# A change to a kernel

A Trainium2 kernel in raw Bass. Each change is traced through the code before it is run; then its result is given, and at the end why.

## The inputs

From the reference program:

~~~python
D_MODEL = 1024
BATCH = 1
SEQ = 512
DEPTH = 1
PLE_DIM = 256
M_HEADS = 4
M_HEAD_DIM = 128
M_WIDTH = M_HEADS * M_HEAD_DIM
M_CHUNK = 64
A_HEADS = 8
A_KV_GROUPS = 2
A_HEAD_DIM = 64
A_WIDTH = A_HEADS * A_HEAD_DIM
KV_WIDTH = A_KV_GROUPS * A_HEAD_DIM
CMP_BLOCK = 32
CMP_STRIDE = 16
CMP_HIDDEN = 128
SEL_BLOCK = 64
N_SELECT = 16
WINDOW = 512
A_Q_BLOCK = 32
ALIBI_MAX = 8.0
MIX_WIDTH = M_WIDTH + A_WIDTH
IN_WIDTH = 4 * M_WIDTH + 2 * M_HEADS + A_WIDTH + 6 * KV_WIDTH + 3 * A_HEADS
D_FF = 2048
CONV_WIDTH = 3
EPS = 1e-6
NEG = -1e30
BIG = 1e30
DEPTH_2 = 2
GRID_W = 64
N_META = 16
HEAD_DIM = 64
ATTN_HEADS = 8
ATTN_KV_HEADS = 2
ATTN_GROUP = ATTN_HEADS // ATTN_KV_HEADS
ATTN_WIDTH = ATTN_HEADS * HEAD_DIM
ATTN_KV_WIDTH = ATTN_KV_HEADS * HEAD_DIM
NA_HEADS = 8
NA_WIDTH = NA_HEADS * HEAD_DIM
NA_KH_MAX = 8
NA_KW = 16
Q_BLOCK = 128
ROPE_THETA = 10000.0
IN_COLS = ATTN_WIDTH * 2 + ATTN_KV_WIDTH * 2 + NA_WIDTH * 4 + D_MODEL * 2
_drawn_inputs = setup_inputs
def setup_inputs(seed=0):
    out = dict(first_inputs(seed))
    for name, value in second_inputs(seed + 1).items():
        if name != "x":
            out[name + "_2"] = value
    return out
def setup_inputs(seed=0):
    import zlib
    import numpy as np
    out = dict(_drawn_inputs(seed))
    spreads = {}
    factors = {'mlstm_norm_g': 3.014,
     'cmp_pos_k': 8.0,
     'cmp_pos_v': 8.0,
     'conv_b': 6.287,
     'ple_norm_g': 7.346,
     'norm_g_2': 6.982,
     'q_norm_g_2': 8.0,
     'k_norm_g_2': 8.0,
     'na_rpb_2': 8.0}
    for name, (base, spread) in spreads.items():
        noise = np.random.default_rng([zlib.crc32(name.encode()), seed]).standard_normal(out[name].shape)
        drawn = base * np.exp(spread * noise) if base else spread * noise
        out[name] = __import__('jax').numpy.asarray(drawn.astype(out[name].dtype))
    for name, factor in factors.items():
        out[name] = (out[name] * factor).astype(out[name].dtype)
    return out
~~~

## The kernel

This version passes the check below. Parts that the changes do not touch are left out, as marked.

~~~python
import math
from contextlib import ExitStack
import concourse.bass as bass
import numpy as np
from concourse import mybir
F32, F32R, BF16 = mybir.dt.float32, mybir.dt.float32r, mybir.dt.bfloat16
ALU, ACT, AX = mybir.AluOpType, mybir.ActivationFunctionType, mybir.AxisListType
P = 128
S, D = 512, 1024
KT, TT = D // P, S // P
EPS, NEG = 1e-6, -1e30
PLE, FF = 256, 2048
MH, MD = 4, 128
AH, AG, AD = 8, 2, 64
# ... lines 15 to 25 left out
META = 16
# ... lines 27 to 82 left out
    at, out = 0, {}
# ... lines 84 to 87 left out
class Tally:
    def step(self, *operands, **options):
        return self
    matmul = transpose = activation = dma_start = then_inc = wait_ge = memset = step
    tensor_tensor = tensor_scalar = scalar_tensor_tensor = tensor_copy = reciprocal = step
    reduce_max = reduce_sum = tensor_tensor_scan = tensor_tensor_reduce = step
class Queue:
# ... lines 95 to 99 left out
    def wait_ge(self, sem, value):
        if self.passed.get(sem.name, 0) < value:
            self.e.wait_ge(sem, value)
            self.passed[sem.name] = value
    def close(self, stage):
        self.ends[stage] = self.latest
class Signal:
    def __init__(self, sem, queue, step=1, stream=False):
        self.sem, self.queue, self.step, self.stream = sem, queue, step, stream
# ... lines 109 to 111 left out
    def __call__(self, *event):
# ... lines 113 to 118 left out
        return self.sem, self.step
    def at(self, *event):
        return self.sem, self.value[event] if self.counted else self.value.get(event, self.step)
# ... lines 122 to 126 left out
    def at(self, *event):
        for s in self.signals:
            if s.has(*event):
                return s.at(*event)
        assert not self.signals[0].counted, event
        return self.signals[0].at(*event)
# ... lines 133 to 144 left out
def program(nc, A):
    ctx = ExitStack()
    with ctx:
        def semaphore(name):
            return ctx.enter_context(nc.semaphore(name))
        PE, AC, DV, PO, SP = queues = [Queue(e, n) for e, n in (
            (nc.tensor, "pe"), (nc.scalar, "act"), (nc.vector, "dve"), (nc.gpsimd, "pool"), (nc.sync, "sp"))]
        compute = (PE, AC, DV, PO)
        signals, rings = [], []
        def signal(queue, name, **how):
            signals.append(Signal(semaphore(name), queue, **how))
            return signals[-1]
# ... lines 157 to 161 left out
        def fence(queue, stage, of=compute):
            for other in of:
                if other.ends.get(stage):
                    queue.wait_ge(*other.ends[stage])
# ... lines 166 to 184 left out
        UNIT = 2048
        RING, AHEAD = 3, 2
        raw_at = [region(4 * UNIT) for _ in range(RING)]
        raw = [place(f"w_raw{i}", [P, UNIT], F32, raw_at[i])[0] for i in range(RING)]
        wlo = [place(f"w_lo{i}", [P, UNIT], F32R, raw_at[i])[0] for i in range(RING)]
        whi = [fixed(f"w_hi{i}", [P, UNIT], F32R) for i in range(RING)]
# ... lines 191 to 196 left out
        own_pair, own_head = small_consts[:, 6:6 + AH], small_consts[:, 6 + AH:6 + 2 * AH]
# ... lines 198 to 378 left out
        for p_ in range(2):
# ... lines 380 to 384 left out
        for l in range(2):
# ... lines 386 to 393 left out
            first_unit["mixed", l] = len(units)
# ... lines 395 to 398 left out
                plan(A["w_o_na_2"][l, :, :], 0, 4, [(c, c + 256)])
# ... lines 400 to 406 stand in the diff
        evac = Either(evac_a, evac_d, x_added, h_low_d)
        next_unit, unit_end, bank_of = {}, {}, {}
        emptied_with = {("cmp2", n): ("cmp", n) for n in range(2)}
        def unit_landed(u):
            pieces = units[u][0]
            return w_landed[u % RING].at(u, len(pieces) - 1 if pieces[0][0] is not None else 1)
        def unit_view(t, u):
            _, kts, n, _ = units[u]
            return t[u % RING][:, 0:kts * n].rearrange("p (k n) -> p k n", k=kts)
        def pe_unit():
            u = next_unit[PE]
            next_unit[PE] += 1
            if not units[u][3]:
                PE.wait_ge(*unit_landed(u))
                return unit_view(raw, u), None, u
            PE.wait_ge(*w_high.at(u))
            PE.wait_ge(*w_low.at(u))
            return unit_view(whi, u), unit_view(wlo, u), u
        def ac_split():
            u = next_unit[AC]
            next_unit[AC] += 1
            if u < len(units) and units[u][3]:
# ... lines 429 to 442 stand in the diff
                u = next_unit[SP]
                next_unit[SP] += 1
                if u >= RING:
                    SP.wait_ge(*product.at(*unit_end.get(u - RING, ())))
                pieces, kts, n, _ = units[u]
                i = u % RING
                dst = unit_view(raw, u)
                for j, (at, width, src) in enumerate(pieces):
# ... lines 451 to 507 left out
        def ac_copy(dst, src, key, scale=None):
# ... lines 509 to 511 left out
        def dv_copy(dst, src, key, scale=None):
# ... lines 513 to 517 left out
        def ac_features_steps(keys, dsts, n, scale=None):
            for j, key in enumerate(keys):
                if j == len(keys) - 1:
                    ac_split()
                if j % 2 == 0:
                    ac_copy(dest(dsts[j], n), feature_view(bank_of[key], n), key, scale(j) if callable(scale) else scale)
# ... lines 524 to 536 stand in the diff
            for t, (t0, tn) in enumerate(tiles):
                b = pe_bank(dense, *name, t)
                pe_tokens(act, t0, tn, w, 0, cn, bank[0:tn, b, 0:cn]).then_inc(*product(*name, t))
                if t == len(tiles) - 1:
                    unit_end[w[2]] = (*name, t)
                yield
        def ac_tokens_steps(name, tiles, dst_of, func=None, cn=256):
            for t, (t0, tn) in enumerate(tiles):
                if t == len(tiles) - 1:
# ... lines 546 to 551 left out
                elif t % 2 == 0:
                    ac_copy(dst, src, (*name, t))
# ... lines 554 to 567 stand in the diff
                for n, stage_ in enumerate(stages):
                    if 0 <= step - n < len(items):
                        stage_(items[step - n])
        def drain(steps):
            for _ in steps:
                pass
        def all_of(*parts):
            for p_ in parts:
                yield from p_
        def first_steps(steps, n):
            for _ in range(n):
                yield next(steps)
        def filled(items, fill, total, *stages_, apart=False):
# ... lines 581 to 593 left out
            drain(fill)
# ... lines 595 to 602 left out
        ones_set, small_in = signal(PO, "ones_set"), landing("small_in")
# ... lines 604 to 614 left out
        def ac_residual_steps(name, n, squares_free=None, acc_free=None):
            for k in range(KT):
                if k % 2:
                    ac_split()
                if squares_free:
# ... lines 620 to 628 left out
                    else:
                        if k > 2:
# ... lines 631 to 641 stand in the diff
                DV.wait_ge(*squared.at(name, 0))
            else:
                DV.wait_ge(*square_sum.at(name, k - 1))
            DV.e.tensor_tensor(acc[:, 0:n], acc[:, 0:n], sq[k % 2][:, 0:n], ALU.add).then_inc(*square_sum(name, k))
# ... lines 646 to 651 stand in the diff
# ... lines 652 to 658 left out
        def pe_sums(name, n):
            PE.wait_ge(*square_sum.at(name, KT - 1))
            PE.wait_ge(*ones_set.at())
            for t, (t0, tn) in enumerate(tok_tiles(n)):
# ... lines 663 to 689 left out
        def dv_norm(name, gain, n, before=None):
# ... lines 691 to 706 left out
        def ac_norm(name, n, before=None):
# ... lines 708 to 725 left out
        def sp_x_in():
# ... lines 727 to 731 left out
            SP.e.dma_start(prm[:, :], A["params"][:, :]).then_inc(*small_in("params"))
            for name, dst in (("rot", rot[:, :]), ("spread", spread[:, :]), ("qscale", qscale), ("hsel", hsel),
                              ("own_pair", own_pair), ("own_head", own_head)):
                sp_table(name, dst, small_in)
            sp_fetch(3)
        def po_x_in():
# ... lines 738 to 745 stand in the diff
# ... lines 746 to 750 left out
            AC.wait_ge(*small_in.at("own_head"))
            ac_split()
        def pe_x_in():
# ... lines 754 to 764 left out
            PE.wait_ge(*small_in.at("own_head"))
            PE.wait_ge(*x_copied.at(2 * TT - 1))
            pe_row("ln1", S)
        def dv_x_in():
# ... lines 769 to 773 left out
            DV.wait_ge(*small_in.at("own_head"))
            DV.wait_ge(*x_squared.at(TT - 1))
# ... lines 776 to 781 stand in the diff
# ... lines 782 to 787 left out
        cmp_zero, block_made = signal(PO, "cmp_zero"), signal(DV, "block_made")
        hid_a, hid_d, cmp_made = signal(AC, "hid_a"), signal(DV, "hid_d"), signal(PE, "cmp_made")
        v_turned = signal(PE, "v_turned")
        H1 = h_of("ln1")
        tiles1 = [(t * P, P) for t in range(TT)]
        def sp_project1():
# ... lines 794 to 802 left out
            for n, w2 in enumerate(("cmp_k_w2", "cmp_v_w2")):
                for p_ in range(2):
                    SP.e.dma_start(cw2[:, n, p_ * AD:p_ * AD + AD], A[w2][:, :]).then_inc(*cw2_in(n, p_))
# ... lines 806 to 828 left out
        def pe_project1():
            pe_gates()
            for a in range(2):
                drain(pe_features_steps(dense_1, [("mq", 2 * a + j) for j in range(2)], S, H1))
            pe_rows()
            for a in range(2):
                drain(pe_features_steps(dense_1, [("mk", 2 * a + j) for j in range(2)], S, H1))
            for a in range(2):
                drain(pe_tokens_steps(dense_1, ("mv", a), tiles1, H1))
# ... lines 838 to 840 left out
        def ac_project1():
# ... lines 842 to 847 left out
            AC.e.activation(gr["f"], bank[32:32 + MH, b, 0:S], ACT.Identity,
                            bias=param("gate_b", 1, 1, slice(0, MH))).then_inc(*gate_in())
# ... lines 850 to 854 left out
            AC.e.activation(gr["a"], gr["a"], ACT.Ln, bias=ones[0:MH, 0:1]).then_inc(*row_exp("ln"))
            for a in range(2):
                drain(ac_features_steps([("mq", 2 * a + j) for j in range(2)], [mqT[:, 2 * a + j, :] for j in range(2)], S,
# ... lines 858 to 860 left out
            for a in range(2):
                drain(ac_features_steps([("mk", 2 * a + j) for j in range(2)], [mkT[:, 2 * a + j, :] for j in range(2)], S))
# ... lines 863 to 868 stand in the diff
# ... lines 869 to 884 left out
            for a in range(2):
                drain(dv_features_steps([("mq", 2 * a + j) for j in range(2)], [mqT[:, 2 * a + j, :] for j in range(2)], S,
                                        scale=MD ** -0.5))
            DV.wait_ge(*rows_turned.at())
            DV.e.tensor_copy(col4[:, 0:2, :, :].rearrange("p a t h -> p (a t h)"),
                             bank[:, bank_of["rows turned",], 0:2 * TT * MH]).then_inc(*evac_d("rows turned"))
            for a in range(2):
                drain(dv_features_steps([("mk", 2 * a + j) for j in range(2)], [mkT[:, 2 * a + j, :] for j in range(2)], S))
            for a in range(2):
# ... lines 894 to 905 stand in the diff
# ... lines 906 to 912 left out
            for h in range(MH + 1):
                for s in range(TT):
                    if h < MH:
# ... lines 916 to 966 left out
        def dv_mlstm_steps():
# ... lines 968 to 998 left out
            DV.wait_ge(*hm_squared.at(MH * TT - 1))
# ... lines 1000 to 1005 left out
            for t in range(TT):
                g = mo[:, t, :].rearrange("p (h d) -> p h d", h=MH)
                DV.e.scalar_tensor_tensor(g, g, 1.0, hm_v[:, t, :, :], ALU.add, ALU.mult).then_inc(*den_step("gated", t))
# ... lines 1009 to 1022 stand in the diff
                PE.wait_ge(*block_made.at(n))
                b = pe_bank(dense_1, "hid", n, 1)
                for p_ in range(2):
                    w1, _, u = pe_unit()
                    for j in range(16):
                        jj = 16 * p_ + j
                        ins = PE.e.matmul(bank[:, b, 0:2 * NC], w1[:, j, :], block[:, jj, :], start=jj == 0, stop=jj == CB - 1)
                    ins.then_inc(*product("hid", n, p_))
                    unit_end[u] = ("hid", n, p_)
                    if p_ == 0:
# ... lines 1033 to 1045 left out
        def ac_compress_steps():
            for n in range(2):
# ... lines 1048 to 1057 left out
                AC.e.activation(h3, h3, ACT.Tanh, scale=math.sqrt(2 / math.pi)).then_inc(*hid_a(n, "tanh"))
# ... lines 1059 to 1064 stand in the diff
                else:
# ... lines 1066 to 1068 left out
        def dv_compress_steps():
            for n in range(2):
                for j in range(2):
                    DV.wait_ge(*evac.at("kv", j))
                DV.wait_ge(*cmp_zero.at("block"))
# ... lines 1074 to 1076 left out
                for g in range(AG):
                    rows = slice(g * AD, (g + 1) * AD)
                    ins = DV.e.tensor_tensor(block[rows, :, g * NC:(g + 1) * NC], bass_windows(kvT[rows, n, :]),
# ... lines 1080 to 1086 stand in the diff
                DV.e.tensor_tensor(h3, h3, hx, ALU.mult).then_inc(*hid_d(n, "cube"))
                yield
                DV.wait_ge(*hid_a.at(n, "tanh"))
# ... lines 1090 to 1103 stand in the diff
                          compress, compress):
                next(steps)
                yield
            for q in queries:
                drain(q)
        def mo_at(a):
            return lambda t: (mo[:, t, 256 * a:256 * a + 256], lambda x: x)
        def aq_keys(a):
            return [("aq", 2 * a + j) for j in range(2)]
        kv_keys = [("kv", j) for j in range(2)]
        def pe_rest_steps():
# ... lines 1115 to 1117 left out
            compress = pe_compress_steps()
            yield from rest_order(compress, [pe_features_steps(dense_1, aq_keys(a), S, H1) for a in range(2)])
            for n in range(2):
# ... lines 1121 to 1124 left out
                if n == 0:
                    drain(compress)
# ... lines 1127 to 1136 left out
        def ac_rest_steps():
# ... lines 1138 to 1140 left out
            compress = ac_compress_steps()
# ... lines 1142 to 1144 left out
            for n in range(2):
                ac_copy(kvT[:, 2 + n, :], bank[:, bank_of["ksw", n], 0:S], ("ksw", n))
                yield
                if n == 0:
                    drain(compress)
# ... lines 1150 to 1156 left out
                yield
# ... lines 1158 to 1163 stand in the diff
            yield from rest_order(compress, [dv_features_steps(aq_keys(a), [aqT[:, 2 * a + j, :] for j in range(2)], S,
                                                               scale=lambda j, a=a: qscale[:, 2 * a + j:2 * a + j + 1])
                                             for a in range(2)])
            for n in range(2):
# ... lines 1168 to 1189 stand in the diff
                next(rest, None)
            drain(rest)
        def pe_mlstm():
            mlstm_with(pe_mlstm_steps(), pe_rest_steps())
            PE.close("mlstm")
        def ac_mlstm():
            mlstm_with(ac_mlstm_steps(), ac_rest_steps())
            AC.close("mlstm")
        def dv_mlstm():
            mlstm_with(dv_mlstm_steps(), dv_rest_steps())
            DV.close("mlstm")
        def po_mlstm():
            for k in (KT - 3, KT - 2, KT - 1):
                PO.wait_ge(*h_high.at("ln1", k))
# ... lines 1204 to 1210 stand in the diff
        slots_1 = [item for item in items_1 for _ in range(1 if item[1] else 2)]
        slot_1, number_1 = {}, {item: i for i, item in enumerate(items_1)}
        for i, item in enumerate(slots_1):
# ... lines 1214 to 1286 left out
        def pe_nsa_turn(item):
            t, br, h = item
            s, p_ = slot_1[item], pr_s[number_1[item] % 3]
# ... lines 1290 to 1372 left out
        def pe_mlstm_out_steps():
# ... lines 1374 to 1379 left out
            yield from pe_residual_steps(dense_n, "mix m", h_of("m"), 4, S)
        def ac_mlstm_out_steps():
# ... lines 1382 to 1389 left out
            yield from ac_residual_steps("mix m", S)
        def dv_mlstm_out_steps():
# ... lines 1392 to 1405 stand in the diff
            PE.close("nsa")
        def ac_nsa():
            fence(AC, "mlstm")
            filled(items_1, ac_mlstm_out_steps(), 12, ac_nsa_score, ac_nsa_turn, ac_nsa_value, apart=True)
            AC.close("nsa")
        def dv_nsa():
            fence(DV, "mlstm")
            filled(items_1, dv_mlstm_out_steps(), 12, dv_nsa_score, dv_nsa_turn, dv_nsa_value, apart=True)
# ... lines 1414 to 1420 stand in the diff
            fence(PE, "nsa")
# ... lines 1422 to 1429 left out
            drain(pe_residual_steps(dense_4, "ln2", A_in, 4, S))
            PE.close("mix_out")
        def ac_mix_out():
# ... lines 1433 to 1436 left out
            drain(ac_residual_steps("ln2", S, squares_free="ln1"))
            AC.close("mix_out")
        def dv_mix_out():
            fence(DV, "nsa")
            for k in range(4):
                DV.wait_ge(*product.at("a", k))
                DV.wait_ge(*h_high.at("a", k))
                DV.e.tensor_tensor(H_lo[:, 4 + k, 0:S], bank[:, bank_of["a", k], :], H_hi[:, 4 + k, 0:S].bitcast(F32),
# ... lines 1445 to 1453 stand in the diff
        H2 = h_of("ln2")
        def g_of(p_):
            return G_hi, G_lo, lambda k: (g_high.at(KT * p_ + k), g_low.at(KT * p_ + k))
        def gate_key(c):
            return ("gate", c) if c else ("val", c)
        def sp_ffn():
            sp_fetch(first_unit["ffn"] + RING)
            fence(SP, "mix_out")
            SP.e.dma_start(p_rows[:, :, :], A["p"].rearrange("(t q) d -> q t d", q=P)).then_inc(*p_in("p"))
            SP.e.dma_start(meta[:, :], A["meta"][:, :]).then_inc(*p_in("meta"))
            for n, name in enumerate(("na_first", "na_inner", "na_last")):
                sp_table(name, masks[:, n, :], masks_in)
        def pe_ffn():
# ... lines 1467 to 1469 left out
            for p_ in range(2):
# ... lines 1471 to 1479 left out
                drain(pe_residual_steps(dense_4, "ple" if p_ else "half", g_of(p_), KT, S))
        def ac_ffn():
# ... lines 1482 to 1500 left out
            for p_ in range(2):
                pipeline(list(range(KT * p_, KT * p_ + KT)), gate_in, gate_out)
                if p_ == 0:
                    drain(ac_residual_steps("half", S))
                else:
                    drain(ac_residual_steps("ple", S, squares_free="ln2", acc_free=lambda: sums_made.at("ln2")))
        def dv_ffn():
            fence(DV, "mix_out")
            dv_means("ln2", S)
            dv_diag("ln2", S)
            dv_norm("ln2", "ln2", S)
# ... lines 1512 to 1517 stand in the diff
                                          ALU.mult, ALU.add).then_inc(*g_step(c, 1))
# ... lines 1519 to 1535 left out
            for p_ in range(2):
                pipeline(list(range(KT * p_, KT * p_ + KT)), conv_taps, gated)
                drain(dv_residual_steps("ple" if p_ else "half", S, square=p_ == 1))
        def po_ffn():
            fence(PO, "mix_out")
# ... lines 1541 to 1544 left out
            PO.e.tensor_copy(idb[:, :], ident[:, :])
# ... lines 1546 to 1555 stand in the diff
        def pe_project_p(w, ks_):
# ... lines 1557 to 1630 left out
        def dv_ple():
# ... lines 1632 to 1640 left out
            def sum_both(k):
                if k > 0:
# ... lines 1643 to 1647 left out
                    DV.e.tensor_tensor(acc[:, 0:S], acc[:, 0:S], sq[k % 2][:, 0:S], ALU.add)
# ... lines 1649 to 1654 stand in the diff
                DV.wait_ge(*ple_step.at(k))
# ... lines 1656 to 1662 left out
            DV.close("ple")
# ... lines 1664 to 1674 stand in the diff
        def pe_both_norms():
            PE.wait_ge(*g_sum.at(KT - 1))
            PE.wait_ge(*g_sum.at("meta"))
            for n, src in enumerate((acc, acc_g)):
# ... lines 1679 to 1720 left out
        shifted = [(0, 64)] + [(64 + P * t, P) for t in range(3)] + [(S - 64, 64 + META)]
# ... lines 1722 to 1766 left out
        def dv_z_steps(l, half_):
            y = layers[l]
# ... lines 1769 to 1783 stand in the diff
        def kb_keys(l, a):
            return [("kb", l, 2 * a + j) for j in range(2)]
        def vb_at(l, a):
            return lambda t: (layers[l].vb[0:shifted[t][1], t, 256 * a:256 * a + 256], lambda x: x)
        def pe_qkv_b_steps(l):
            act = h_of("norm_" + layers[l].L)
            for keys in (qb_keys, kb_keys):
                for a in range(2):
                    yield from pe_features_steps(dense_l[l], keys(l, a), T2, act)
            for a in range(2):
                yield from pe_tokens_steps(dense_l[l], ("vb", l, a), shifted, act)
        def ac_qkv_b_steps(l):
            y = layers[l]
            for a in range(2):
                yield from ac_features_steps(qb_keys(l, a), [y.qb[:, 2 * a + j, :] for j in range(2)], T2, scale=AD ** -0.5)
            for a in range(2):
                yield from ac_features_steps(kb_keys(l, a), [y.kb[:, 2 * a + j, :] for j in range(2)], T2)
            for a in range(2):
                yield from ac_tokens_steps(("vb", l, a), shifted, vb_at(l, a))
        def dv_qkv_b_steps(l):
            y = layers[l]
            for a in range(2):
                yield from dv_features_steps(qb_keys(l, a), [y.qb[:, 2 * a + j, :] for j in range(2)], T2, scale=AD ** -0.5)
            for a in range(2):
# ... lines 1808 to 1818 stand in the diff
            PE.wait_ge(*q_squared.at(l, r))
            if r == 0:
                for t, (t0, tn) in enumerate(tiles2):
# ... lines 1822 to 1876 left out
        def po_keys(l):
            y = layers[l]
            PO.wait_ge(*k_mean.at(l))
            PO.e.tensor_tensor(y.ks[:, 1, :, :], y.ks[:, 0, :, :], half[:, 0:2 * TT + 2].rearrange("p (t g) -> p t g", g=2),
                               ALU.pow).then_inc(*k_root(l))
# ... lines 1882 to 1932 left out
        def po_queries(l, j):
            y = layers[l]
            if j % 2:
                cols = slice(2 * j - 2, 2 * j + 2)
                PO.wait_ge(*q_mean.at(l, j))
                PO.e.tensor_tensor(y.rs[:, 1, 0:TT, cols], y.rs[:, 0, 0:TT, cols],
                                   half[:, 0:4 * TT].rearrange("p (t x) -> p t x", t=TT), ALU.pow).then_inc(*q_root(l, j))
# ... lines 1940 to 1971 left out
        def ac_qkv(l, fill):
# ... lines 1973 to 2004 left out
            AC.close(("qkv", l))
        def dv_qkv(l, fill):
            y = layers[l]
            fence(DV, ("mixed", 0) if l else "ple")
            if l == 0:
                dv_both_norms()
            else:
# ... lines 2012 to 2021 stand in the diff
            next(fill)
            b = bank_of["vown", l]
            DV.wait_ge(*product.at("vown", l))
            for g in range(2):
                ins = DV.e.tensor_tensor(y.v_own[:, g * 4 * AD:(g + 1) * 4 * AD].rearrange("p (h d) -> p h d", h=4),
                                         bank[:, b, g * AD:(g + 1) * AD].unsqueeze(1).broadcast_to([P, 4, AD]),
# ... lines 2028 to 2034 stand in the diff
            PO.e.memset(y.rs[:, :, :, :], 1.0)
            PO.e.memset(y.k_own[:, :, :], 0.0)
            PO.e.memset(y.q_own[:, :], 0.0)
            PO.e.memset(y.sq_own[:, :], 0.0).then_inc(*own_zero(l))
            if l == 0:
                po_both_norms()
# ... lines 2041 to 2056 stand in the diff
        tile_step = signal(DV, "tile_step")
# ... lines 2058 to 2083 left out
        def dv_meta_probs(l, ph, t, qn, scale=None):
# ... lines 2085 to 2235 left out
        def dv_gqa(l, fill):
# ... lines 2237 to 2270 left out
            z = dv_z_steps(l, 1)
# ... lines 2272 to 2289 stand in the diff
            PE.wait_ge(*g_flip.at(l, n - 2))
# ... lines 2291 to 2379 left out
        def dv_gated_features(l, ph, after):
            y, n = layers[l], layers[l].n_out
            hi, lo = o_parts(l, ph)
            for k in range(4):
# ... lines 2384 to 2396 left out
                if k % 2 == 0:
                    DV.wait_ge(*(evac_d.at("of", l, ph, k) if y.last else of_meta.at(l, ph, k)))
                    DV.wait_ge(*o_high.at(l, o_event(ph), k))
# ... lines 2400 to 2406 stand in the diff
                if k % 2:
# ... lines 2408 to 2414 stand in the diff
        om_turned = signal(PE, "om_turned")
# ... lines 2416 to 2419 left out
        def pe_na(l, fill):
            y = layers[l]
            fence(PE, ("gqa", l))
# ... lines 2423 to 2472 left out
            mix = pe_mixed_steps(l)
# ... lines 2474 to 2489 left out
        def ac_na(l, fill):
# ... lines 2491 to 2527 left out
            mix = ac_mixed_steps(l)
# ... lines 2529 to 2537 left out
        def dv_na(l, fill):
# ... lines 2539 to 2541 left out
            DV.e.tensor_tensor(y.v_own[:, :].rearrange("p (h d) -> p h d", h=NH), bank[:, 6, :].rearrange("p (h d) -> p h d", h=NH),
                               own_head.unsqueeze(2).broadcast_to([P, NH, AD]), ALU.mult).then_inc(*evac_d("vown2", l))
# ... lines 2544 to 2581 left out
            mix = dv_mixed_steps(l)
            filled(items_a, all_of(fill, first_steps(mix, 4)), 6, score, turn, value)
# ... lines 2584 to 2590 left out
            DV.wait_ge(*near_read(l))
# ... lines 2592 to 2605 stand in the diff
        def dense_of(l, n):
            return dense_l[l] if n < 6 else dense_m[l]
        def pe_mixed_steps(l):
            y, n = layers[l], 0
            act_h = h_of("norm_" + y.L)
            for q in range(4):
                for which, (hi, lo) in enumerate(((y.oa_hi, y.oa_lo), (y.ob_hi, y.ob_lo))):
# ... lines 2613 to 2648 left out
        def dv_mixed_steps(l):
            y = layers[l]
            n = y.n_out
# ... lines 2652 to 2659 stand in the diff
                        DV.wait_ge(*product.at(*key))
                        DV.e.scalar_tensor_tensor(gs, gs, 1.0, feature_view(bank_of[key], n), ALU.add, ALU.mult).then_inc(*evac_d(*key))
                        if which:
# ... lines 2663 to 2665 left out
                            DV.wait_ge(*m_high.at(l, k))
# ... lines 2667 to 2677 stand in the diff
# ... lines 2678 to 2680 left out
            drain(mix)
            drain(pe_residual_steps(dense_m[l], mixed_after(l), mixed_of(l), KT, y.n_out))
            PE.close(("mixed", l))
        def ac_mixed(l, mix):
            y = layers[l]
            fence(AC, ("na", l))
            drain(mix)
            drain(ac_residual_steps(mixed_after(l), y.n_out, squares_free="norm_" + y.L,
                                    acc_free=lambda: norm_row.at("first") if l == 0 else sums_made.at("norm_b")))
            AC.close(("mixed", l))
        def dv_mixed(l, mix):
            fence(DV, ("na", l))
# ... lines 2693 to 2703 stand in the diff
        gained, out_written = signal(AC, "gained"), landing("out_written")
        outputs = [(t, f) for t in range(TT) for f in range(2)]
        def pe_out():
            fence(PE, ("mixed", 1))
# ... lines 2708 to 2745 left out
        def pe_program():
# ... lines 2747 to 2753 left out
            for l in range(2):
# ... lines 2755 to 2757 left out
                mix = pe_na(l, z)
                pe_mixed(l, mix)
            pe_out()
        def ac_program():
# ... lines 2762 to 2768 left out
            for l in range(2):
# ... lines 2770 to 2772 left out
                mix = ac_na(l, z)
                ac_mixed(l, mix)
            ac_out()
        def dv_program():
# ... lines 2777 to 2783 left out
            for l in range(2):
                fill = all_of(dv_z_steps(l, 0), dv_qkv_b_steps(l))
                dv_qkv(l, fill)
                z = dv_gqa(l, fill)
                mix = dv_na(l, z)
                dv_mixed(l, mix)
            dv_out()
        def po_program():
            po_x_in()
            po_root("ln1")
# ... lines 2794 to 2808 stand in the diff
# ... lines 2809 to 2815 left out
        def walk():
            next_unit.update({q: 0 for q in queues})
# ... lines 2818 to 2880 left out
~~~

## The check

Each version is built for the chip and then run in the instruction-level simulator with its race detector on. The run must end, and the outputs must be finite and agree with the reference within bounds. A version can fail by a data race, a semaphore race, a deadlock, NaN or inf, wrong values, a read of memory that it has not written, or a refusal by the build. The simulator fills memory that was never written with NaN and refuses most reads of bytes that still belong to an earlier tile.

## Change 1, to the kernel above

~~~diff
--- before.py
+++ after.py
@@ -400,7 +400,7 @@
             plan_cols(A["w_out_2"][l, :, :], 0, D)
         w_landed = [landing(f"w_landed{i}") for i in range(RING)]
         w_high = signal(AC, "w_high", stream=True)
-        w_low = signal(PO, "w_low", stream=True)
+        w_low = signal(DV, "w_low", stream=True)
         product = signal(PE, "product")
         evac_a, evac_d = signal(AC, "evacuated_a"), signal(DV, "evacuated_d")
         x_added, h_low_d = signal(DV, "x_added"), signal(DV, "h_low_d")
@@ -429,14 +429,14 @@
                 n = units[u][1] * units[u][2]
                 AC.wait_ge(*unit_landed(u))
                 AC.e.activation(whi[u % RING][:, 0:n], raw[u % RING][:, 0:n], ACT.Copy).then_inc(*w_high(u))
-        def po_split():
-            u = next_unit[PO]
-            next_unit[PO] += 1
+        def dv_split():
+            u = next_unit[DV]
+            next_unit[DV] += 1
             if u < len(units) and units[u][3]:
                 n = units[u][1] * units[u][2]
-                PO.wait_ge(*unit_landed(u))
-                PO.wait_ge(*w_high.at(u))
-                PO.e.tensor_tensor(wlo[u % RING][:, 0:n], raw[u % RING][:, 0:n], whi[u % RING][:, 0:n].bitcast(F32),
+                DV.wait_ge(*unit_landed(u))
+                DV.wait_ge(*w_high.at(u))
+                DV.e.tensor_tensor(wlo[u % RING][:, 0:n], raw[u % RING][:, 0:n], whi[u % RING][:, 0:n].bitcast(F32),
                                    ALU.subtract).then_inc(*w_low(u))
         def sp_fetch(upto):
             while next_unit[SP] < min(upto, len(units)):
@@ -524,13 +524,10 @@
                 yield
         def dv_features_steps(keys, dsts, n, scale=None):
             for j, key in enumerate(keys):
+                if j == len(keys) - 1:
+                    dv_split()
                 if j % 2:
                     dv_copy(dest(dsts[j], n), feature_view(bank_of[key], n), key, scale(j) if callable(scale) else scale)
-                yield
-        def po_features_steps(keys):
-            for j, key in enumerate(keys):
-                if j == len(keys) - 1:
-                    po_split()
                 yield
         def pe_tokens_steps(dense, name, tiles, act, cn=256):
             w = pe_unit()
@@ -554,14 +551,11 @@
                 yield
         def dv_tokens_steps(name, tiles, dst_of, cn=256):
             for t, (t0, tn) in enumerate(tiles):
+                if t == len(tiles) - 1:
+                    dv_split()
                 if t % 2:
                     dst, shape = dst_of(t)
                     dv_copy(dst, shape(bank[0:tn, bank_of[(*name, t)], 0:cn]), (*name, t))
-                yield
-        def po_tokens_steps(tiles):
-            for t in range(len(tiles)):
-                if t == len(tiles) - 1:
-                    po_split()
                 yield
         def pipeline(items, *stages):
             for step in range(len(items) + len(stages) - 1):
@@ -631,11 +625,6 @@
                             AC.wait_ge(*square_sum.at(name, k - 2))
                         AC.e.activation(sq[k % 2][:, 0:n], X[:, k, 0:n], ACT.Square).then_inc(*squared(name, k))
                 yield
-        def po_residual_steps():
-            for k in range(KT):
-                if k % 2:
-                    po_split()
-                yield
         def dv_sum_squares(name, k, n):
             DV.wait_ge(*squared.at(name, k))
             if k == 1:
@@ -646,6 +635,8 @@
         def dv_residual_steps(name, n, square=True):
             for k in range(KT):
                 b = bank_of[name, k]
+                if k % 2:
+                    dv_split()
                 DV.wait_ge(*product.at(name, k))
                 DV.e.tensor_tensor(dest(X[:, k, 0:n], n), feature_view(b, n), dest(X[:, k, 0:n], n),
                                    ALU.add).then_inc(*x_added(name, k))
@@ -738,8 +729,6 @@
             PO.e.memset(ones[:, :], 1.0)
             PO.e.memset(half[:, :], -0.5)
             PO.e.memset(var[:, 0:2, :], 1.0).then_inc(*ones_set())
-            PO.wait_ge(*small_in.at("own_head"))
-            po_split()
         def ac_x_in():
             for t in range(TT):
                 AC.wait_ge(*x_in[t][0].at())
@@ -776,6 +765,7 @@
             DV.wait_ge(*ones_set.at())
             DV.e.tensor_scalar(var[:, 0, 0:TT], var[:, 2, 0:TT], 1.0 / D, EPS, ALU.mult, ALU.add).then_inc(*mean_made("ln1"))
             dv_diag("ln1", S)
+            dv_split()
             dv_norm("ln1", "ln1", S)
         dense_1 = ring(0, 1, 2, 3)
         gate_in, gates_turned = signal(AC, "gate_in"), signal(PE, "gates_turned")
@@ -863,6 +853,8 @@
             for a in range(2):
                 drain(ac_tokens_steps(("mv", a), tiles1, mv_at(a)))
         def dv_project1():
+            dv_split()
+            dv_split()
             b = bank_of["gates turned",]
             DV.wait_ge(*gates_turned.at())
             DV.e.tensor_scalar(ag[:, :, :], bank[:, b, 0:P].rearrange("p (t g) -> p t g", t=TT)[:, :, 8:],
@@ -894,12 +886,6 @@
                 drain(dv_tokens_steps(("mv", a), tiles1, mv_at(a)))
         def po_project1():
             po_norm("ln1", S)
-            po_split()
-            po_split()
-            for a in range(4):
-                drain(po_features_steps([0, 1]))
-            for a in range(2):
-                drain(po_tokens_steps(tiles1))
             PO.e.memset(mv[:, :, :, MD:MD + 1], 1.0).then_inc(*mv_ones())
         def pe_mlstm_steps():
             for h in range(MH):
@@ -1009,14 +995,10 @@
                 DV.wait_ge(*den_step.at("gated", t))
                 DV.e.tensor_tensor(g, g, msq[:, 0, t, :].unsqueeze(2).broadcast_to([P, MH, MD]), ALU.mult).then_inc(*mo_made(t))
                 yield
-        def po_mlstm_steps():
-            for step in range(TT * (MH + 1)):
-                yield
+        def po_mlstm_root():
             PO.wait_ge(*den_step.at("mean"))
             PO.e.tensor_tensor(msq[:, 0, :, :].rearrange("p t h -> p (t h)"), msq[:, 1, :, :].rearrange("p t h -> p (t h)"),
                                half[:, 0:TT * MH], ALU.pow).then_inc(*mroot_made())
-            for t in range(TT):
-                yield
         def pe_compress_steps():
             for n in range(2):
                 yield
@@ -1059,6 +1041,7 @@
                 yield
                 AC.wait_ge(*cmp_made.at(n))
                 if n == 0:
+                    AC.wait_ge(*cmp_zero.at("k"))
                     for g in range(AG):
                         rows = slice(g * AD, (g + 1) * AD)
                         ins = AC.e.activation(kcT[rows, 0:NC], bank[rows, bank_of[("cmp", "cmp2")[g], n], 0:NC], ACT.Copy)
@@ -1080,7 +1063,9 @@
                                              pe[rows].unsqueeze(2).broadcast_to([AD, CB, NC]), ALU.add)
                 ins.then_inc(*block_made(n))
                 yield
-                yield
+                dv_split()
+                yield
+                dv_split()
                 DV.wait_ge(*hid_a.at(n, "square"))
                 DV.e.tensor_scalar(h3, h3, 0.044715, 1.0, ALU.mult, ALU.add).then_inc(*hid_d(n, "square"))
                 DV.wait_ge(*hid_d.at(n, "square"))
@@ -1090,14 +1075,6 @@
                 DV.e.scalar_tensor_tensor(h3, h3, 1.0, hx, ALU.add, ALU.mult).then_inc(*hid_d(n, "gated"))
                 DV.wait_ge(*hid_d.at(n, "gated"))
                 DV.e.tensor_scalar(hx, h3, 0.5, None, ALU.mult).then_inc(*hid_d(n, "gelu"))
-            yield
-        def po_compress_steps():
-            for n in range(2):
-                yield
-                po_split()
-                yield
-                po_split()
-                yield
             yield
         def rest_order(compress, queries):
             for steps in (compress, queries[0], queries[0], compress, compress, queries[1], compress, queries[1],
@@ -1158,6 +1135,8 @@
         def dv_rest_steps():
             for a in range(2):
                 for t in range(TT):
+                    if t == TT - 1:
+                        dv_split()
                     yield
             yield from dv_features_steps(kv_keys, [kvT[:, j, :] for j in range(2)], S)
             compress = dv_compress_steps()
@@ -1168,22 +1147,10 @@
                 yield
                 if n == 0:
                     drain(compress)
+                dv_split()
                 yield
                 DV.wait_ge(*v_turned.at(n))
                 DV.e.tensor_copy(vs[:, n, :, :].rearrange("p t c -> p (t c)"), bank[:, bank_of["vs", n], :]).then_inc(*evac_d("vs", n))
-                yield
-        def po_rest_steps():
-            for a in range(2):
-                yield from po_tokens_steps(tiles1)
-            yield from po_features_steps(kv_keys)
-            compress = po_compress_steps()
-            yield from rest_order(compress, [po_features_steps(aq_keys(a)) for a in range(2)])
-            for n in range(2):
-                yield
-                if n == 0:
-                    drain(compress)
-                po_split()
-                yield
                 yield
         def mlstm_with(steps, rest):
             for _ in steps:
@@ -1204,7 +1171,7 @@
                 PO.wait_ge(*h_low.at("ln1", k))
             PO.e.memset(block[:, :, :], 0.0).then_inc(*cmp_zero("block"))
             PO.e.memset(kcT[:, :], 0.0).then_inc(*cmp_zero("k"))
-            mlstm_with(po_mlstm_steps(), po_rest_steps())
+            po_mlstm_root()
             PO.close("mlstm")
         pair_order = [0, 4, 1, 5, 2, 6, 3, 7]
         items_1 = [(t, br, h) for t in range(TT) for br in range(3) for h in ([0] if br == 0 else pair_order)]
@@ -1392,14 +1359,12 @@
             for k in range(4):
                 yield
             yield from dv_residual_steps("mix m", S, square=False)
-        def po_mlstm_out_steps():
+        def po_mlstm_out():
             for k in range(4):
                 PO.wait_ge(*evac_a.at("m feat", k))
                 PO.wait_ge(*h_high.at("m", k))
                 PO.e.tensor_tensor(H_lo[:, k, 0:S], m_rows[k % 2][:, :], H_hi[:, k, 0:S].bitcast(F32),
                                    ALU.subtract).then_inc(*h_low_p("m", k))
-                yield
-            yield from po_residual_steps()
         def pe_nsa():
             fence(PE, "mlstm")
             filled(items_1, pe_mlstm_out_steps(), 12, pe_nsa_score, pe_nsa_turn, pe_nsa_value, apart=True)
@@ -1414,7 +1379,7 @@
             DV.close("nsa")
         def po_nsa():
             fence(PO, "mlstm")
-            drain(po_mlstm_out_steps())
+            po_mlstm_out()
             PO.close("nsa")
         A_in = H_hi[:, 4:8, :], H_lo[:, 4:8, :], lambda k: (h_high.at("a", k), h_low.at("a", k))
         def pe_mix_out():
@@ -1445,9 +1410,6 @@
                                    ALU.subtract).then_inc(*h_low_d("a", k))
             drain(dv_residual_steps("ln2", S))
             DV.close("mix_out")
-        def po_mix_out():
-            drain(po_residual_steps())
-            PO.close("mix_out")
         p_in, masks_in, conv_zero = landing("p_in"), landing("masks_in"), signal(PO, "conv_zero")
         g_conv, g_step, g_tanh = signal(AC, "g_conv"), signal(DV, "g_step"), signal(AC, "g_tanh")
         g_high, g_low = signal(AC, "g_high"), signal(DV, "g_low")
@@ -1512,6 +1474,7 @@
             DV.wait_ge(*conv_zero.at())
             def conv_taps(c):
                 n = c % NB
+                dv_split()
                 DV.wait_ge(*g_conv.at(c))
                 DV.wait_ge(*evac_a.at("gate", c))
                 DV.e.scalar_tensor_tensor(acc_[n][:, :], conv[n][:, 1:S + 1], param("conv_w", 16 + c), acc_[n][:, :],
@@ -1546,10 +1509,6 @@
             for n in range(NB):
                 ins = PO.e.memset(conv[n][:, 0:2], 0.0)
             ins.then_inc(*conv_zero())
-            for p_ in range(2):
-                for c in range(KT):
-                    po_split()
-                drain(po_residual_steps())
         ple_step, ple_sq, g_sum = signal(DV, "ple_step"), signal(AC, "ple_sq"), signal(DV, "g_sum")
         H3 = h_of("ple")
         P_in = G_hi, G_lo, lambda k: (h_high.at("p", k), h_low.at("p", k))
@@ -1649,6 +1608,11 @@
                     DV.e.tensor_tensor(acc_g[:, 0:S], acc_g[:, 0:S], gain_sq[k % 2][:, :], ALU.add).then_inc(*g_sum(k))
             for k in range(KT):
                 j = k % 2
+                if j == 0:
+                    if k // 2 < 2:
+                        dv_split()
+                    if k // 2 > 0:
+                        dv_split()
                 DV.wait_ge(*evac_a.at("pg", k // 2, j))
                 DV.wait_ge(*evac_a.at("pp", k))
                 DV.e.scalar_tensor_tensor(gate[:, j, :], gate[:, j, :], 1.0, pp[:, k, :], ALU.add, ALU.mult).then_inc(*ple_step(k))
@@ -1664,11 +1628,6 @@
         def po_ple():
             po_root("ple")
             po_norm("ple", S)
-            for q in range(4):
-                if q < 2:
-                    po_split()
-                if q > 0:
-                    po_split()
             PO.close("ple")
         first_step, first_made = signal(DV, "first_step"), signal(DV, "first_made")
         Y2 = [layers[0].z[:, 2, 0:S], layers[0].z[:, 3, 0:S]]
@@ -1769,15 +1728,12 @@
             n = y.n_out
             for k in range(4):
                 key = ("z", l, half_, k)
+                if k % 2:
+                    dv_split()
                 zs = dest(y.z[:, k, 0:n], n)
                 DV.wait_ge(*z_tanh.at(l, half_, k))
                 DV.wait_ge(*product.at(*key))
                 DV.e.scalar_tensor_tensor(zs, zs, 1.0, feature_view(bank_of[key], n), ALU.add, ALU.mult).then_inc(*evac_d(*key))
-                yield
-        def po_z_steps():
-            for k in range(4):
-                if k % 2:
-                    po_split()
                 yield
         def qb_keys(l, a):
             return [("qb", l, 2 * a + j) for j in range(2)]
@@ -1808,11 +1764,6 @@
                 yield from dv_features_steps(kb_keys(l, a), [y.kb[:, 2 * a + j, :] for j in range(2)], T2)
             for a in range(2):
                 yield from dv_tokens_steps(("vb", l, a), shifted, vb_at(l, a))
-        def po_qkv_b_steps():
-            for a in range(4):
-                yield from po_features_steps([0, 1])
-            for a in range(2):
-                yield from po_tokens_steps(shifted)
         def pe_rope(l, r):
             n = r % 2
             b4 = pe_bank(turned_q[l], "rope", l, r)
@@ -2012,10 +1963,13 @@
                 dv_means("norm_b", T2)
                 dv_diag("norm_b", T2)
                 dv_norm("norm_b", "norm_b", T2)
+            dv_split()
             dv_keys(l)
+            dv_split()
             dv_queries(l, 0)
             dv_scaled_keys(l)
             dv_queries(l, 1)
+            dv_split()
             dv_queries(l, 2)
             next(fill)
             dv_queries(l, 3)
@@ -2028,7 +1982,7 @@
                                          own_pair[:, 4 * g:4 * g + 4].unsqueeze(2).broadcast_to([P, 4, AD]), ALU.mult)
             ins.then_inc(*evac_d("vown", l))
             DV.close(("qkv", l))
-        def po_qkv(l, fill):
+        def po_qkv(l):
             y = layers[l]
             fence(PO, ("mixed", 0) if l else "ple")
             PO.e.memset(y.ks[:, :, :, :], 1.0)
@@ -2041,16 +1995,9 @@
             else:
                 po_root("norm_b")
                 po_norm("norm_b", T2)
-            for n in range(6):
-                if n % 2:
-                    po_split()
-                if n == 1:
-                    po_keys(l)
-                elif n > 2:
-                    po_queries(l, n - 3)
-            next(fill)
-            po_queries(l, 3)
-            next(fill)
+            po_keys(l)
+            for j in range(4):
+                po_queries(l, j)
             PO.close(("qkv", l))
         m_scored, m_max, m_step = signal(PE, "m_scored"), signal(DV, "m_max"), signal(DV, "m_step")
         m_exp, m_sum, m_turned, m_flip = signal(AC, "m_exp"), signal(DV, "m_sum"), signal(PE, "m_turned"), signal(AC, "m_flip")
@@ -2272,18 +2219,15 @@
             dv_gated_features(l, "g", lambda k: next(z) if k % 2 else None)
             DV.close(("gqa", l))
             return z
-        def po_gqa(l, fill):
+        def po_gqa(l):
             y = layers[l]
             fence(PO, ("qkv", l))
-            drain(fill)
             if not y.last:
                 st = y.stat[:, 0, :, :]
                 PO.wait_ge(*mq_step.at(l, "mean"))
                 PO.e.tensor_tensor(st[:, 0, 3:4], st[:, 0, 2:3], half[:, 0:1], ALU.pow).then_inc(*mq_root(l))
-            z = po_z_steps()
-            po_gated_features(l, "g", lambda k: next(z) if k % 2 else None)
+            po_gated_features(l, "g")
             PO.close(("gqa", l))
-            return z
         def pe_meta_queries(l):
             y, n = layers[l], AH * TT
             PE.wait_ge(*g_exp.at(l, n - 2))
@@ -2400,7 +2344,7 @@
                     DV.e.tensor_tensor(lo[:, k, 0:n], y.z[:, k, 0:n], hi[:, k, 0:n].bitcast(F32),
                                        ALU.subtract).then_inc(*o_low_d(l, o_event(ph), k))
                 after(k)
-        def po_gated_features(l, ph, after):
+        def po_gated_features(l, ph):
             y, n = layers[l], layers[l].n_out
             hi, lo = o_parts(l, ph)
             for k in range(4):
@@ -2408,7 +2352,6 @@
                     PO.wait_ge(*o_high.at(l, o_event(ph), k))
                     PO.e.tensor_tensor(lo[:, k, 0:n], y.z[:, k, 0:n], hi[:, k, 0:n].bitcast(F32),
                                        ALU.subtract).then_inc(*o_low_p(l, o_event(ph), k))
-                after(k)
         a_scored, a_taken, a_min, a_exp = signal(PE, "a_scored"), signal(DV, "a_taken"), signal(DV, "a_min"), signal(AC, "a_exp")
         a_turned, a_flip_a, a_flip_d = signal(PE, "a_turned"), signal(AC, "a_flip_a"), signal(DV, "a_flip_d")
         a_flip, a_valued = Either(a_flip_a, a_flip_d), signal(PE, "a_valued")
@@ -2592,14 +2535,11 @@
             dv_gated_features(l, "n", lambda k: next(mix) if k < 2 else None)
             DV.close(("na", l))
             return mix
-        def po_na(l, fill):
+        def po_na(l):
             fence(PO, ("gqa", l))
-            mix = po_mixed_steps()
-            drain(all_of(fill, first_steps(mix, 4)))
             PO.wait_ge(*near_read(l))
-            po_gated_features(l, "n", lambda k: next(mix) if k < 2 else None)
+            po_gated_features(l, "n")
             PO.close(("na", l))
-            return mix
         mixed_sum, m_high, m_low = signal(DV, "mixed_sum"), signal(AC, "m_high"), signal(DV, "m_low")
         def mixed_after(l):
             return "out" if layers[l].last else "norm_b"
@@ -2652,8 +2592,12 @@
             for q in range(4):
                 for which in range(2):
                     for j in range(2):
+                        if j:
+                            dv_split()
                         yield
                     for j in range(2):
+                        if j:
+                            dv_split()
                         k, sl, key = 2 * q + j, 2 * which + j, ("mo", l, q, which, j)
                         gs = dest(y.sg[:, sl, 0:n], n)
                         DV.wait_ge(*evac_a.at("mg", l, q, which, j))
@@ -2667,11 +2611,6 @@
                             DV.e.scalar_tensor_tensor(y.M_lo[:, k, 0:n], s0, 0.5, y.M_hi[:, k, 0:n].bitcast(F32), ALU.mult,
                                                       ALU.subtract).then_inc(*m_low(l, k))
                         yield
-        def po_mixed_steps():
-            for n in range(32):
-                if n % 2:
-                    po_split()
-                yield
         def mixed_of(l):
             return layers[l].M_hi, layers[l].M_lo, lambda k: (m_high.at(l, k), m_low.at(l, k))
         def pe_mixed(l, mix):
@@ -2693,11 +2632,6 @@
             drain(mix)
             drain(dv_residual_steps(mixed_after(l), layers[l].n_out))
             DV.close(("mixed", l))
-        def po_mixed(l, mix):
-            fence(PO, ("na", l))
-            drain(mix)
-            drain(po_residual_steps())
-            PO.close(("mixed", l))
         def sp_mixed(l):
             sp_fetch(first_unit["qkv", l + 1] + RING if l == 0 else len(units))
         turn_o = ring(0, 1, 2, 3, 4, 5, 6)
@@ -2794,15 +2728,12 @@
             po_project1()
             po_mlstm()
             po_nsa()
-            po_mix_out()
             po_ffn()
             po_ple()
             for l in range(2):
-                fill = all_of(po_z_steps(), po_qkv_b_steps())
-                po_qkv(l, fill)
-                z = po_gqa(l, fill)
-                mix = po_na(l, z)
-                po_mixed(l, mix)
+                po_qkv(l)
+                po_gqa(l)
+                po_na(l)
             po_out()
         def sp_program():
             sp_x_in()
~~~

### Trace

1. Hunks in order.
 - `w_low` becomes a signal of DV, and `po_split` becomes `dv_split`. It writes `wlo[u % RING]`, reads `raw` and `whi`, and waits on `unit_landed` and `w_high`.
 - The generators `po_features_steps`, `po_tokens_steps`, `po_residual_steps`, `po_compress_steps`, `po_rest_steps`, `po_z_steps`, `po_qkv_b_steps` and `po_mixed_steps` go. The DV counterparts gain `dv_split` calls.
 - `po_x_in` loses its own_head wait and one split; `dv_x_in` gains the split.
 - `po_project1` keeps `po_norm` and the `mv` memset. `po_mlstm_steps` shrinks to `po_mlstm_root`.
 - `ac_compress_steps` gains `AC.wait_ge(*cmp_zero.at("k"))`.
 - `po_mix_out` and `po_mixed` go, with their fence and closes.
 - `conv_taps`, `dv_ple` and `dv_qkv` gain splits. `po_qkv`, `po_gqa` and `po_na` lose `fill`.

2. Does DV make as many splits as PO made, so that `next_unit[DV]` stays aligned with PE?
 - x_in: 1 and 1. project1: PO 2+4+2 = 8; DV 2 + mq 2 + mk 2 + mv 2 = 8.
 - mlstm: PO 2+1+4+2+2 = 11; DV the same: tokens 2, kv 1, compress 4, aq 2, ksw 2.
 - "mix m" 4, "ln2" 4. ffn: 2 × (8+4) = 24 on both.
 - ple: PO takes 1, 2, 1, 1 for q = 0..3. DV at k = 0, 2, 4, 6 takes 1, 2, 1, 1. Both make 5.
 - Each layer: z 2, qkv_b 6, qkv 3, z 2, mixed 16 (8 pairs of two), residual 4. DV matches each.
 The counts agree everywhere, so units and streamed semaphore values line up.

3. Is the operation legal on DV? Its inputs `raw` and `whi...bitcast(F32)` are SBUF tiles taken over all partitions, so both start at partition 0. The different-quadrant hang on the Trainium skill's VectorE page does not arise. Output is F32R in SBUF; DV already subtracts into `H_lo` the same way. `wlo` lies on `raw` at the same address: an elementwise in-place write. A two-input operation has no 2-port mode, so the split-halves overlap hazard described there does not apply.

4. Can `wlo` overwrite bytes another engine still uses? AC's read of `raw` completes before `w_high(u)`, which DV awaits. PE's reads of unit u-3 precede `SP.wait_ge(*product.at(*unit_end.get(u - RING, ())))`, then the load, then `unit_landed(u)`, which DV also awaits. PE waits on `w_low.at(u)` under the same name. The slot cycle closes.

5. Can DV's new waits form a cycle in the first projections? SP fetches three units in x_in. DV takes unit 0 before `dv_norm`, while AC's split of it follows AC's own_head wait. Units 1 and 2 are split at the head of `dv_project1`; AC's two matching calls lie in left-out lines. During mq a=0, at j=1, DV splits unit 3, slot 0, which the gates unit vacates. During mq a=1 it splits unit 4, slot 1, which needs the product of unit 1, mq a=0; its odd copy is already issued. AC's split at j=1 follows only its j=0 copy, whose weights were split two units earlier. No wait runs backward.

6. Residual loop: could AC hold `w_high` behind `x_added(k)`? `ac_split()` stands first in AC's odd trip. At k=1 AC needs at most `x_added(0)`, which DV issued at k=0. At k=5 AC has passed k=4 with `square_sum(2)`, which DV's earlier trips supply provided its sum lags by at most two; the sum call is in left-out lines. At k=7 the shift is the same. With `square=False` there is no sum.

7. Compress: DV yields after `block_made`, splits, yields, splits, then waits for `hid_a.at(n, "square")`. The old PO sequence was yield, split, yield, split, yield, so positions are kept for n=0 and n=1. The remaining question is whether AC splits before its tanh waits for "cube". No split appears after the tanh line, so AC's calls fall earlier, in left-out lines; their exact place is unseen.

8. conv_taps: at c=0, a middle c and c=7 the split precedes `g_conv.at(c)`. DV has already issued `gated(c-2)`, so AC can come to trip c. Unit ahead by two needs the product of unit c-1 only.

9. Mixed: the second-loop split at j=1 needs AC beyond j=0, where AC may await DV's sum; DV has issued j=0's sum and even waits for `m_high` there. dv_ple at k=2 needs AC beyond q=0, whose `x_added("norm_a", 0)` and `x_added("norm_a", 1)` are out. In `dv_qkv` the splits precede keys, queries 0 and queries 2, the places PO had. In `dv_z_steps` the split precedes a wait on AC's `z_tanh` of the same trip, so that coupling existed already.

10. Which orders passed through PO's `w_low` into PE and are now gone? The memset of `kcT` formerly reached AC as PO, `w_low`, PE, `cmp_made`. Now AC would write `kcT[rows, 0:NC]` unordered with the memset, except that the added `cmp_zero.at("k")` orders it. `block` has DV's `cmp_zero.at("block")`. `idb` is copied before the `conv_zero` increment; DV awaits that before its ffn splits, so PE still inherits the order through DV's `w_low`. `mv_ones` and `own_zero` are named signals whose waiters are left out.

11. PO also runs earlier now. `po_project1` sets `mv`'s column after `po_norm("ln1")`, disjoint from the copied columns. `po_mlstm` still awaits `h_high` and `h_low` of ln1 for k = 5, 6, 7 before clearing `block` and `kcT`. Whether those regions share bytes with something alive in project1 is decided by left-out allocations. `po_mlstm_out` sits after `fence(PO, "mlstm")`, `po_ffn` after "mix_out", `po_qkv` after "ple" or ("mixed", 0), and `po_na` keeps `near_read`.

12. Removed closes: `fence` skips an engine with `if other.ends.get(stage)`. After "mix_out" PO has no end, but its last writes, `h_low_p("m", 3)`, are in the "nsa" end which `fence(DV, "nsa")` awaits. For ("mixed", l), `fence(DV, ("na", l))` covers PO and the DV end carries it on. PO itself did nothing but splits in these stages.

13. Weighing: no printed line gives a failure. The riskiest new access is AC's `kcT` write against PO's memset, closed by `AC.wait_ge(*cmp_zero.at("k"))`. What remains is a possible alias under PO's earlier memsets (a data race) or an unseen AC split position (a deadlock). The forecast is that the version should pass.

Verdict before the run: it passes the check (chance of passing: 80 in 100).

### Result

The version passed the check. It also gave the right result on a Trainium2 chip.

## Why change 1 passed

A near version failed with a data race:

~~~text
RaceCondition: Single-core race (core 0)
WRITE(kc_69) without proper synchronization with prior op WRITE(kc_69) which is Pool instruction #16, but this WRITE is only synchronized with Pool instructions through #15.
Prior Instruction I-15751 :  PL Memset out=[dt.float32@kc_69_set:[[32, 128], [1, 32]]] mode=Const constant=0  update:S[cmp_zero]++1
Current Instruction I-10871 : ACT Activation wait:S[cmp_made]>=1 out=[dt.float32@kc_69_set:[[32, 64], [1, 31]]] in=[dt.float32@bank_set+512:[[4096, 64], [1, 31]], 0, 1, 0] func=ActivationFunctionType.Copy 
~~~

From that version to this one:

~~~diff
--- before.py
+++ after.py
@@ -1042,4 +1042,5 @@
                 AC.wait_ge(*cmp_made.at(n))
                 if n == 0:
+                    AC.wait_ge(*cmp_zero.at("k"))
                     for g in range(AG):
                         rows = slice(g * AD, (g + 1) * AD)
~~~

The weakest place is `kcT`. Pool clears it in `PO.e.memset(kcT[:, :], 0.0).then_inc(*cmp_zero("k"))`, and ScalarE then writes `kcT[rows, 0:NC]`.

Before the change Pool issued its later `po_split` calls after that memset, so their `w_low` increments carried the order to PE and on through `cmp_made` to ScalarE. With `w_low` moved to VectorE that route is gone. `DV.wait_ge(*cmp_zero.at("block"))` still passes on the first memset only, through `block_made` and PE.

The near version shows the gap. Its ScalarE write I-10871 waits only on `cmp_made` and is "only synchronized with Pool instructions through #15", while the `kc` memset I-15751 is Pool instruction #16; likely #15 is the `block` memset. This version differs by the one line `AC.wait_ge(*cmp_zero.at("k"))`, which waits for the memset's own increment.

The deciding rule comes from the message and the code: two engines writing the same bytes need a semaphore path from the first write to the second. The Trainium skill's architecture page agrees that engines are ordered only through semaphores. Whether the near version goes wrong on a chip is not run.

The trace in hindsight. Step 10 decided it: it named the lost route from Pool through `w_low` and PE to `cmp_made`, and closed it with the added `cmp_zero.at("k")`; step 13 ranked that access first. The recount of splits in step 2 holds (8, 11, 24, 5, and 16 in the mixed stage).



Steps 5, 6, 7 and 11 rested partly on left-out lines: the gates unit, the lag of the square sum, ScalarE's split places in compress, and the aliasing of Pool's earlier memsets. The pass settles these for the checker: no deadlock and no race was reported.

To carry over. When a stream of work moves from one engine to another, list every earlier write of the old engine whose order reached other engines only through that stream's semaphore, and check that each is covered by some other wait, as the `kcT` memset needs here.
